# A change to a kernel

A Trainium2 kernel in raw Bass. Each change is traced through the code before it is run; then its result is given, and at the end why.

## The inputs

From the reference program:

~~~python
D_MODEL = 1024
BATCH = 1
SEQ = 256
DEPTH = 2
MEM_LEN = 256
D_FF = 2816
LN_EPS = 1e-5
RMS_EPS = 1e-6
ROPE_THETA = 10000.0
DEEPNORM_ALPHA = (2 * DEPTH) ** 0.25
DEEPNORM_BETA = (8 * DEPTH) ** -0.25
Q_BLOCK = 128
NEG_INF = -1e30
N_BRANCHES = 4
GMLP_CHUNK = 128
GMLP_GROUPS = 4
GMLP_WIDTH = 512
GMLP_GROUP_DIM = GMLP_WIDTH // GMLP_GROUPS
CONV_WIDTH = 512
CONV_K = 3
MLA_HEADS = 8
MLA_Q_RANK = 256
MLA_KV_RANK = 128
MLA_NOPE = 64
MLA_ROPE = 32
MLA_V = 64
NSA_HEADS = 8
NSA_KV_GROUPS = 2
NSA_HPG = NSA_HEADS // NSA_KV_GROUPS
NSA_DIM = 64
NSA_KV_WIDTH = NSA_KV_GROUPS * NSA_DIM
CMP_BLOCK = 32
CMP_STRIDE = 16
SLC_BLOCK = 64
SLC_TOPK = 8
WINDOW = 512
XATTN_HEADS = 4
XATTN_DIM = 128
IN_SPLITS = (GMLP_WIDTH, GMLP_WIDTH,
             CONV_WIDTH, CONV_WIDTH, CONV_WIDTH,
             MLA_Q_RANK, MLA_KV_RANK, MLA_ROPE,
             NSA_HEADS * NSA_DIM) + (NSA_KV_WIDTH,) * 6 + (NSA_HEADS * 3,) + (D_MODEL,) * N_BRANCHES
IN_WIDTH = sum(IN_SPLITS)
def setup_inputs(seed=0):
    out = dict(first_inputs(seed))
    for name, value in second_inputs(seed + 1).items():
        if name != "x":
            out[name + "_2"] = value
    return out
def setup_inputs(seed=0):
    import zlib
    import numpy as np
    out = dict(_drawn_inputs(seed))
    spreads = {}
    factors = {'b_in': 5.232,
     'gmlp_ln_g': 8.0,
     'gmlp_ln_b': 8.0,
     'gmlp_bs': 8.0,
     'mla_qnorm_g': 8.0,
     'mla_kvnorm_g': 8.0,
     'nsa_pe_k': 25.384,
     'nsa_pe_v': 8.0,
     'ple_norm_2': 14.339,
     'gla_gate_bias_2': 3.507,
     'gla_head_norm_2': 3.908,
     'lru_conv_b_2': 3.083,
     'lru_ba_2': 64.0,
     'lru_bx_2': 42.167,
     'hgrn_lb_logits_2': 8.0,
     'hgrn_head_norm_2': 2.842}
    for name, (base, spread) in spreads.items():
        noise = np.random.default_rng([zlib.crc32(name.encode()), seed]).standard_normal(out[name].shape)
        drawn = base * np.exp(spread * noise) if base else spread * noise
        out[name] = __import__('jax').numpy.asarray(drawn.astype(out[name].dtype))
    for name, factor in factors.items():
        out[name] = (out[name] * factor).astype(out[name].dtype)
    return out
~~~

## The kernel

This version passes the check below. Parts that the changes do not touch are left out, as marked.

~~~python
from contextlib import ExitStack
import numpy as np
import concourse.bass as bass
from concourse import mybir
P = 128
F32 = mybir.dt.float32
F32R = mybir.dt.float32r
BF16 = mybir.dt.bfloat16
ACT = mybir.ActivationFunctionType
ALU = mybir.AluOpType
AX = mybir.AxisListType
D = 1024
T = 256
DC = D // P
TT = T // P
FF = 2816
FC = FF // P
DEPTH = 2
ALPHA = float((2 * DEPTH) ** 0.25)
LN_EPS, RMS_EPS = 1e-5, 1e-6
N_CMP, CMP = 15, 16
NEG = -1e30
Z_QL, Z_KVL, Z_V, Z_KC, Z_VC, Z_MISC, Z_KS, Z_KW, Z_VS, Z_VW, Z_Q = 0, 2, 3, 7, 8, 9, 10, 11, 12, 13, 14
Z_CC, Z_CH, Z_CB, Z_U, Z_N = 18, 22, 26, 30, 34
Z_UP, UP_CHUNKS = 21, 14
Z_GATES = 4 * DC
# ... lines 27 to 29 left out
RING = 4
# ... lines 31 to 47 left out
    ffn = 3 * FC
    first = (2 * ffn + Z_N + 3 + Z_GATES + 4 * 4 + DC
             + 4 + 4 + 4 + 4)
# ... lines 51 to 77 left out
def tables():
# ... lines 79 to 117 left out
    after = (p[None] > p[:, None]) * NEG
# ... lines 119 to 122 left out
class Tally:
    def __init__(self):
        self.n, self.it, self.per = {}, None, {}
# ... lines 126 to 128 left out
    def up(self, key, k=1):
        self.n[key] = self.n.get(key, 0) + k
        return self.value(key)
    def enter(self, it, per):
        self.it, self.per, self.start = it, per, dict(self.n)
    def leave(self, trips):
        for key, k in self.per.items():
            grown = self.n.get(key, 0) - self.start.get(key, 0)
            assert grown == k, (key, grown, k)
            self.n[key] = self.start.get(key, 0) + k * trips
        grown = {k for k in self.n if self.n[k] != self.start.get(k, 0)}
        assert grown <= set(self.per), grown - set(self.per)
        self.it, self.per = None, {}
def build_program(nc, stream, small, table, masks, mix_w, mix_b, wcmp, x_in, mem_in, p_in, out):
# ... lines 143 to 146 left out
    with ctx:
        def sb(name, shape, dt=F32):
            return ctx.enter_context(nc.sbuf_tensor(name, shape, dt))
        def sem(name):
            return ctx.enter_context(nc.semaphore(name))
        raw = sb("raw", [P, RAW, 1024])
# ... lines 153 to 160 stand in the diff
        G = sb("G", [P, 2, DC, T])
        BH = sb("BH", [P, DC, T], F32R)
        BL = sb("BL", [P, DC, T], F32R)
# ... lines 164 to 175 left out
        S2 = sb("S2", [P, 512])
        S3 = sb("S3", [P, 512])
        S4 = sb("S4", [P, 512])
        EPS = sb("EPS", [P, 3])
# ... lines 180 to 185 left out
        KC = sb("KC", [P, 2, CMP])
        VCs = sb("VCs", [CMP, P])
        VCB = sb("VCB", [P, 4, P])
# ... lines 189 to 194 stand in the diff
        hi_done, lo_done, block_begun = sem("hi_done"), sem("lo_done"), sem("block_begun")
# ... lines 196 to 201 stand in the diff
        lam_abs, gate_abs, gate_ln, cum_ready, cum_exp, k_decayed = (sem("lam_abs"), sem("gate_abs"), sem("gate_ln"),
                                                                     sem("cum_ready"), sem("cum_exp"), sem("k_decayed"))
        lconv_done, lconv_hi, lconv_split = sem("lconv_done"), sem("lconv_hi"), sem("lconv_split")
        lru_arg, lru_a, lru_var, lru_sqrt = sem("lru_arg"), sem("lru_a"), sem("lru_var"), sem("lru_sqrt")
        gelu_arg, gelu_tanh, tanh_done = sem("gelu_arg"), sem("gelu_tanh"), sem("tanh_done")
        f_bounded, f_logged, states_done = sem("f_bounded"), sem("f_logged"), sem("states_done")
        o_squared, o_rstd = sem("o_squared"), sem("o_rstd")
        outs_scaled, outs_hi, outs_split = sem("outs_scaled"), sem("outs_hi"), sem("outs_split")
        act_step, dve_step = sem("act_step"), sem("dve_step")
        dve_act, dve_pe, act_dve, act_pe = sem("dve_act"), sem("dve_pe"), sem("act_dve"), sem("act_pe")
        scores_ready, pt_ready, o_ready, o_taken, y_ready = (sem("scores_ready"), sem("pt_ready"), sem("o_ready"),
                                                             sem("o_taken"), sem("y_ready"))
        out_stored, pool_const = sem("out_stored"), sem("pool_const")
        aside_ready, aside_taken = sem("aside_ready"), [sem(f"aside_taken{i}") for i in range(4)]
        lat_sq, lat_rstd, lat_scaled, lat_hi, lat_split = (sem("lat_sq"), sem("lat_rstd"), sem("lat_scaled"), sem("lat_hi"),
                                                           sem("lat_split"))
# ... lines 218 to 223 left out
        def col(name, i=0, k=1):
            a = cols[name][0]
            return SM[:, a + i:a + i + k]
# ... lines 227 to 229 left out
        ONES, IDF = tab("ones"), tab("ident")
# ... lines 231 to 238 left out
        HH, HL = BH, BL
        EB = M
        HID = W8
# ... lines 242 to 247 left out
        def nsa_unit(u):
# ... lines 249 to 251 left out
            return dict(q=Z[s, Z_Q + c, :], k=Z[s, k, :], v=lambda kt: VSW[:, 2 * br + kt, s], row=64 * g, width=64, c=c,
                        first=False, last=u % 4 == 3, opens=u % 4 == 0, gate=3 * (4 * g + c) + 1 + br, scale=0.125, full=False)
# ... lines 254 to 259 left out
        def _(sp):
# ... lines 261 to 277 left out
        def _(pool):
# ... lines 279 to 295 left out
        def _(pe):
            t = Tally()
            t.n.update(block=0, chunk=0)
            def claim():
                m = t.n["chunk"]
                t.up("chunk")
                b = m % RING
                if m >= RING:
                    pe.wait_ge(bank_taken[b], t.value(("round", b)))
                t.up(("round", b))
                return R[:, b, :]
# ... lines 307 to 310 left out
            def three(o, w, hi, lo, start, stop, begins=False, end=None):
                i = pe.matmul(o, wh[w], hi, start=start, stop=False, skip_group_check=True)
                if begins:
                    i.then_inc(block_begun, 1)
                pe.matmul(o, wh[w], lo, start=False, stop=False, skip_group_check=True)
# ... lines 316 to 322 stand in the diff
                    for k in range(k_tiles):
# ... lines 324 to 332 stand in the diff
                    outs.append(claim())
                for k in range(DC):
# ... lines 335 to 347 stand in the diff
                o = [claim(), claim()]
                for b in range(tiles // per):
                    s = weights()
                    for kk in range(per):
                        k = b * per + kk
                        for tt in range(TT):
# ... lines 354 to 361 left out
                            if last:
                                i.then_inc(chunk_ready, 1)
                    if between is not None:
                        between(b)
            def from_dve(k=1):
                pe.wait_ge(dve_pe, t.up(dve_pe, k))
            def from_act(k=1):
                pe.wait_ge(act_pe, t.up(act_pe, k))
            def taken(m):
                pe.wait_ge(bank_taken[m % RING], m // RING + 1)
            def split_ready(k):
# ... lines 373 to 381 left out
            def need(s, k=1):
                pe.wait_ge(s, t.up(s, k))
# ... lines 384 to 395 stand in the diff
                    for c in range(DC):
# ... lines 397 to 403 stand in the diff
                        up_pair()
                        down(j)
                    t.leave((FC - 2) // 4)
# ... lines 407 to 409 left out
            def stats(n, wait):
                o = claim()
                for c in range(n[0]):
                    wait(c)
                    i = pe.matmul(o[:, 0:T], ONES, n[1](c), start=c == 0, stop=c == n[0] - 1, skip_group_check=True)
                i.then_inc(chunk_ready, 1)
            def norm(n, src, mean, wait=None, centring=None, scaling=None):
                if mean:
                    stats((n, src), wait)
                if centring is not None:
                    centring()
                stats((n, lambda c: W8[:, c, :]), lambda c: from_act())
                if scaling is not None:
                    scaling()
            def scores(u, a):
                S = Y[:, u % 2, :]
                if a["full"]:
                    for tt in range(TT):
                        i = pe.matmul(S[:, tt * T:tt * T + T], a["q"][:, tt * P:tt * P + P], a["k"], start=True, stop=True,
                                      skip_group_check=True)
# ... lines 430 to 444 left out
            def values(u, a):
# ... lines 446 to 455 left out
                lo = 0 if a["full"] else P
# ... lines 457 to 699 left out
            def hgrn():
# ... lines 701 to 714 left out
                def outer(j):
                    copied_of("hgrn", f"kt{j}")
                    kv = [spare(f"kv{j}a"), spare(f"kv{j}b")]
                    for m in range(2):
                        for h in range(2):
                            for r in range(2):
                                a, w, k = slice(64 * r, 64 * r + 64), (2 * m + h) * P, (2 * m + h) * P
                                v = (2 * j + h) * P
                                i = pe.matmul(kv[r][:, w:w + P], KT[a, j, k:k + P], V[a, m, v:v + P], start=True, stop=True,
                                              skip_group_check=True)
                                if m == 1 and h == 1:
                                    i.then_inc(aside_ready, 1)
                def read(j):
# ... lines 728 to 730 left out
                    for h in range(2):
                        for n in range(4):
                            a, w = (2 * n + h) * P, h * T + n * 64
                            i = pe.matmul(o[:, w:w + 64], S[:, a:a + P], Z[:, 2 * j + h, n * 64:n * 64 + 64], start=True, stop=True,
                                          skip_group_check=True)
# ... lines 736 to 781 left out
                first = t.n["chunk"]
                together(3, BH, BL, piece_ready)
                for _ in range(DC - 3):
                    dense(BH, BL)
# ... lines 786 to 792 stand in the diff
                norm(DC, xs, True, lambda c: from_dve())
                first = mixer(l)
                from_dve()
                dense(BH, BL)
                def mem_keys():
                    dense(BH, BL)
                    dense(BH, BL)
                def mem_values():
                    dense(BH, BL)
# ... lines 802 to 819 stand in the diff
                        dense(BH[:, 2:4, :], BL[:, 2:4, :], k_tiles=2)
                norm(DC, None, False, scaling=project)
                together(2, XH, XL, split_ready)
# ... lines 823 to 827 left out
        def _(act):
            t = Tally()
            t.n.update(hi=0, chunk=0, begun=1)
            def split_next():
                n = t.n["hi"]
                if t.it is None and n >= NB:
                    return
                act.wait_ge(raw_landed[n % RAW], t.up(("raw", n % RAW), 16))
                if n >= SPLIT:
                    act.wait_ge(block_begun, t.up("begun"))
                t.up("hi")
                act.activation(wh[:, n % SPLIT, :], raw[:, n % RAW, :], ACT.Copy).then_inc(hi_done, 1)
            def step(i):
                i.then_inc(act_step, 1)
                act.wait_ge(act_step, t.up(act_step))
            def give_dve(i):
                i.then_inc(act_dve, 1)
                act.wait_ge(act_dve, t.up(act_dve))
            def give_pe(i):
                i.then_inc(act_pe, 1)
                act.wait_ge(act_pe, t.up(act_pe))
            def from_dve(k=1):
                act.wait_ge(dve_act, t.up(dve_act, k))
            def chunk():
                m = t.n["chunk"]
                act.wait_ge(chunk_ready, t.up("chunk"))
                t.up(("round", m % RING))
                return m, R[:, m % RING, :]
            def skip(k):
                for _ in range(k):
                    m = t.n["chunk"]
                    t.up("chunk")
                    t.up(("round", m % RING))
            def take(i, m, wait=True):
                i.then_inc(bank_taken[m % RING], 1)
                if wait:
                    act.wait_ge(bank_taken[m % RING], t.value(("round", m % RING)))
# ... lines 865 to 870 left out
            def need(s, k=1):
                act.wait_ge(s, t.up(s, k))
            def roots(stage, j, buffers):
                o = ready_of(stage, f"ss{j}")
# ... lines 875 to 885 stand in the diff
                    split_next()
# ... lines 887 to 892 stand in the diff
                        pair(j + 1)
                        split_next()
                    t.leave((FC - 2) // 4)
# ... lines 896 to 904 left out
            def norm(n, src, mean, scale, eps, bias, hi, keep=False, squared=None, made=None):
                act.preload_act_table_set("natural_log_exp_and_others")
                if mean:
                    skip(1)
                for c in range(n):
                    from_dve()
                    give_pe(act.activation(W8[:, c, :], src(c), ACT.Square))
                    if squared is not None:
                        squared(c)
                rstd(n, scale, eps)
                if not keep:
                    act.preload_act_table_set("exp_and_others")
                if hi is not None:
                    for c in range(n):
                        from_dve()
                        b = 0.0 if bias is None else bias(c)
                        give_dve(act.activation(hi[:, c, :], W8[:, c, :], ACT.Identity, bias=b))
                        if made is not None:
                            made(c)
            def softmax(u, a):
# ... lines 925 to 927 left out
                for tt in range(TT):
                    i = act.activation(PR[:, b, cuts[tt]:cuts[tt + 1]], S[:, cuts[tt]:cuts[tt + 1]], ACT.Exp, scale=a["scale"],
                                       bias=nm[:, b, tt:tt + 1], accum_out=ls[:, b, tt:tt + 1])
# ... lines 931 to 960 left out
                def up():
                    for _ in range(3):
                        split_next()
                    skip(8)
                    for j in range(4):
                        m, o = chunk()
                        act.activation(KM[0:64, 2 * j, :], o[0:64, 0:T], ACT.Copy)
                        take(act.activation(KM[64:128, 2 * j + 1, :], o[64:128, 0:T], ACT.Copy), m, wait=False)
                    for tt in range(TT):
                        m, o = chunk()
                        take(act.activation(VM[:, tt, :], o, ACT.Copy), m, wait=False)
                    o = ready("place")
                    act.activation(KM[64:128, 0:8:2, :], o[64:128, 0:T].unsqueeze(1).to_broadcast([64, 4, T]),
                                   ACT.Copy).then_inc(kv_up, 1)
                    took(act.activation(KM[0:64, 1:8:2, :], o[0:64, 0:T].unsqueeze(1).to_broadcast([64, 4, T]), ACT.Copy), "place")
# ... lines 976 to 1057 left out
            def cross():
                for tt in range(TT):
                    m, o = chunk()
                    take(act.activation(Z[:, 8 + 2 * tt:10 + 2 * tt, :].rearrange("p a t -> p (a t)"), o, ACT.Copy), m, wait=False)
# ... lines 1062 to 1069 left out
                for _ in range(4):
                    split_next()
                skip(DC)
# ... lines 1073 to 1079 stand in the diff
                    split_next()
                    plain(Z[:, z, :], scale)
                for j in range(4):
# ... lines 1083 to 1086 left out
                act.activation(BH[:, 0:4, :], Z[:, 22:26, :], ACT.Copy).then_inc(lconv_hi, 1)
# ... lines 1088 to 1091 left out
                act.activation(LC[:, 3, :], LC[:, 3, :], ACT.Ln, bias=EPS[:, 2:3]).then_inc(gate_ln, 1)
# ... lines 1093 to 1110 left out
                for j in range(8):
                    m, o = chunk()
                    take(act.activation(W8[:, j, :], o[:, 0:T], ACT.Tanh, scale=0.5, bias=LC[:, 1 + j // 4, j % 4:j % 4 + 1]), m,
                         wait=False)
# ... lines 1115 to 1135 left out
                def gate(j):
                    split_next()
                    m, o = chunk()
                    act.activation(M[:, 4 + j, :], o[:, 0:T], ACT.Tanh, scale=0.5).then_inc(tanh_done, 1)
# ... lines 1140 to 1142 left out
                act.activation(g, g, ACT.Tanh, scale=0.7978845608028654).then_inc(gelu_tanh, 1)
                for j in range(1, 4):
                    gate(j)
                piece_hi(0, flat(O[:, 0:2, :]))
                split_next()
# ... lines 1148 to 1157 stand in the diff
                def silu_part(c):
                    split_next()
                    m, o = chunk()
                    if c >= 8:
                        evicted(12 + c - 8)
                    act.activation(W8[:, c % 8, :], o[:, 0:T], ACT.Tanh, scale=0.5).then_inc(tanh_done, 1)
                def logs(b):
                    need(f_bounded)
                    v = W8[:, 4 * b:4 * b + 4, :]
                    act.activation(v, v, ACT.Ln).then_inc(f_logged, 1)
# ... lines 1168 to 1233 left out
                for c in range(16):
                    silu_part(c)
                    aside(c)
# ... lines 1237 to 1245 stand in the diff
                act.activation(IDB[:, :], IDF, ACT.Copy)
                give_pe(act.activation(CMSK[:, :, :].rearrange("p a b -> p (a b)"), Z[:, 1, P:T], ACT.Copy))
            split_next()
            for c in range(DC):
                act.wait_ge(x_landed[c // 4], 16)
                give_dve(act.activation(XH[:, c, :], X[:, c, :], ACT.Copy))
                if c == 3:
                    split_next()
# ... lines 1254 to 1263 stand in the diff
                act.dma_start(BSR, mix_b[l]).then_inc(mix_landed, 16)
                mixer(l)
# ... lines 1266 to 1290 stand in the diff
                def projected(c):
# ... lines 1292 to 1298 stand in the diff
                act.wait_ge(bank_taken[m % RING], t.value(("round", m % RING)))
                for c in range(DC):
                    split_next()
                    m, o = chunk()
                    take(act.activation(W8[:, c, :], o[:, 0:T], ACT.Tanh, scale=0.5), m)
                    act.sem_inc(act_dve, 1)
                    t.up(act_dve)
            norm(DC, xs, False, 1.0 / D, 1, None, None)
            for q in range(4):
                act.wait_ge(stored_ready, 2 * q + 2)
                act.dma_start(out[:, 2 * q:2 * q + 2, :], X[:, 2 * q:2 * q + 2, :]).then_inc(out_stored, 16)
            act.wait_ge(out_stored, 64)
        @block.vector
        def _(dve):
            t = Tally()
            t.n.update(chunk=0)
            def step(i):
                i.then_inc(dve_step, 1)
                dve.wait_ge(dve_step, t.up(dve_step))
            def give_act(i):
                i.then_inc(dve_act, 1)
                dve.wait_ge(dve_act, t.up(dve_act))
            def give_pe(i):
                i.then_inc(dve_pe, 1)
                dve.wait_ge(dve_pe, t.up(dve_pe))
            def from_act(k=1):
                dve.wait_ge(act_dve, t.up(act_dve, k))
            def chunk():
                m = t.n["chunk"]
                dve.wait_ge(chunk_ready, t.up("chunk"))
                t.up(("round", m % RING))
                return m, R[:, m % RING, :]
            def skip(k):
                for _ in range(k):
                    m = t.n["chunk"]
                    t.up("chunk")
                    t.up(("round", m % RING))
            def take(i, m):
                i.then_inc(bank_taken[m % RING], 1)
                dve.wait_ge(bank_taken[m % RING], t.value(("round", m % RING)))
            def taken():
# ... lines 1340 to 1365 stand in the diff
                return Y[:, n % 4, :]
            def took_of(i, stage, name):
# ... lines 1368 to 1370 left out
            def need(s, k=1):
                dve.wait_ge(s, t.up(s, k))
# ... lines 1373 to 1390 left out
                return Y[:, c // 2, (c % 2) * T:(c % 2) * T + T]
            def add_y(alpha, give):
                for c in range(DC):
# ... lines 1394 to 1406 stand in the diff
                y, v, w = S3[:, 0:width], S2[:, 0:width], S4[:, 0:width] if width > T else S4[:, T:T + width]
                take(ts_(v, o[:, 0:width], scale, eps, ALU.mult, ALU.add), m)
                step(tt_(w, y, y, ALU.mult))
                step(stt(w, w, -0.5, v, ALU.mult, ALU.mult))
                step(stt(y, w, 1.5, y, ALU.add, ALU.mult))
            def norm(n, src, mean, scale, eps, gain, bias, hi, lo, between=0, behind=0):
                if mean:
                    m, o = chunk()
                    for c in range(n):
# ... lines 1416 to 1418 left out
                        else:
                            take(i, m)
                            dve.sem_inc(dve_act, 1)
# ... lines 1422 to 1480 left out
            def mixer(l):
# ... lines 1482 to 1633 left out
                dve.sem_inc(dve_pe, 1)
# ... lines 1635 to 1642 left out
                for h in range(2):
                    v = slice(4 * h, 4 * h + 4)
                    from_act()
                    i = tt_(BL[:, v, :], G[:, 0, v, :], BH[:, v, :].bitcast(F32), ALU.subtract)
                give_pe(i)
            def cross():
# ... lines 1649 to 1655 stand in the diff
                    dve.wait_ge(bank_taken[(base + m) % RING], (base + m) // RING + 1)
                ready = lambda name: ready_of("gla", name)
                took = lambda i, name: took_of(i, "gla", name)
                lam, half_a, half_x, lam_e, gain = (LC[:, r, :] for r in range(5))
# ... lines 1660 to 1746 left out
                heads(1)
                piece_low(0, flat(O[:, 0:2, :]))
# ... lines 1749 to 1756 stand in the diff
                gain, total = LC[:, 4, 1:2], c8[:, 0:4, :].rearrange("p a b -> p (a b)")
                ts_(gain, col("hg_hn"), 0.25, None, ALU.mult)
                l0, l1 = col("lb0", 0, DC), col("lb1", 0, DC)
# ... lines 1760 to 1841 left out
                product(2)
                roots("hgrn", 3, ROOTS_H, o2(3), gain)
# ... lines 1844 to 1861 stand in the diff
                skip(1)
                norm(DC, xs, True, 1.0 / D, LN_EPS, lambda c: col(f"ln2_g{l}", c), lambda c: col(f"ln2_b{l}", c), XH, XL,
# ... lines 1864 to 1879 stand in the diff
                    from_act()
# ... lines 1881 to 1893 stand in the diff
                    skip(1)
                    from_act()
                    step(stt(M[:, c, :], W8[:, c, :], 1.0, M[:, c, :], ALU.add, ALU.mult))
                    give_act(stt(X[:, c, :], M[:, c, :], 0.5, X[:, c, :], ALU.mult, ALU.add))
            norm(DC, xs, False, 1.0 / D, RMS_EPS, lambda c: col("final_g", c), None, None, None)
def in_columns():
    at = np.cumsum([0, 512, 512, 512, 512, 512, 256, 128, 32, 512] + [128] * 6 + [24] + [D] * 4)
    u, v, cb, cc, ch, ql, kvl, kr, q, kc, vc, ks, vs, kw, vw, gt, ga = at[:17]
    run = lambda a, n: list(range(a, a + n))
# ... lines 1903 to 2033 left out
~~~

## The check

Each version is built for the chip and then run in the instruction-level simulator with its race detector on. The run must end, and the outputs must be finite and agree with the reference within bounds. A version can fail by a data race, a semaphore race, a deadlock, NaN or inf, wrong values, a read of memory that it has not written, or a refusal by the build. The simulator fills memory that was never written with NaN and refuses most reads of bytes that still belong to an earlier tile. The race detector takes semaphore waits and drains, with what follows from them, as order. Queue order serves between TensorE's matmuls and transposes, except in the row-tile case below; on another engine it does not order a compute instruction's write after an earlier compute instruction's read, whatever the distance. It also counts as data races, when nothing orders them, two engines on one PSUM bank and 32-partition quadrant, reads included; two matmuls from different row tiles of one tiling mode into one bank and quadrant; and two Pool instructions in which different Q7 cores both read or both write the same 16 partitions, the cores being counted from each operand's start partition. A wait on an engine's compute instruction covers its earlier compute instructions. Most reads of SBUF or PSUM bytes last written under another tensor's name are refused, padding included.

## Change 1, to the kernel above

~~~diff
--- before.py
+++ after.py
@@ -153,8 +153,9 @@
         wh = sb("wh", [P, SPLIT, 1024], F32R)
         wl = sb("wl", [P, SPLIT, 1024], F32R)
         X = sb("X", [P, DC, T])
-        XH = sb("XH", [P, DC, T], F32R)
-        XL = sb("XL", [P, DC, T], F32R)
+        XHB = sb("XHB", [P, DC, T + 2], F32R)
+        XLB = sb("XLB", [P, DC, T + 2], F32R)
+        XH, XL = XHB[:, :, 0:T], XLB[:, :, 0:T]
         W8 = sb("W8", [P, DC, T])
         M = sb("M", [P, DC, T])
         Z = sb("Z", [P, Z_N, T])
@@ -189,6 +190,7 @@
         c8 = sb("c8", [P, 6, 8])
         LB = sb("LB", [P, 3, DC])
         LC = sb("LC", [P, 5, 4])
+        BB = sb("BB", [P, 2, 2])
         Y = ctx.enter_context(nc.psum_tensor("Y", [P, 4, 512], F32))
         R = ctx.enter_context(nc.psum_tensor("R", [P, RING, 512], F32))
         raw_landed = [sem(f"raw_landed{i}") for i in range(RAW)]
@@ -196,6 +198,7 @@
         chunk_ready = sem("chunk_ready")
         bank_taken = [sem(f"bank_taken{i}") for i in range(RING)]
         small_landed, x_landed, wcmp_landed = sem("small_landed"), [sem("x_landed0"), sem("x_landed1")], sem("wcmp_landed")
+        mean_ready = sem("mean_ready")
         lb_shifted, lb_exp, stored_ready = sem("lb_shifted"), sem("lb_exp"), sem("stored_ready")
         mix_landed, in_landed = sem("mix_landed"), sem("in_landed")
         p_split = sem("p_split")
@@ -316,7 +319,7 @@
                 i = pe.matmul(o, wl[w], hi, start=False, stop=stop, skip_group_check=True)
                 if end is not None:
                     i.then_inc(end, 1)
-            def dense(hi, lo, k_tiles=DC, ready=None):
+            def dense(hi, lo, k_tiles=DC, ready=None, width=T):
                 s = weights()
                 for j in range(8 // k_tiles):
                     o = claim()
@@ -324,9 +327,9 @@
                         if ready is not None and j == 0:
                             ready(k)
                         a = (j * k_tiles + k) * P
-                        three(o[:, 0:T], (slice(None), s, slice(a, a + P)), hi[:, k, :], lo[:, k, :], k == 0,
+                        three(o[:, 0:width], (slice(None), s, slice(a, a + P)), hi[:, k, :], lo[:, k, :], k == 0,
                               k == k_tiles - 1, begins=j == 0 and k == 0, end=chunk_ready if k == k_tiles - 1 else None)
-            def together(n, hi, lo, ready):
+            def together(n, hi, lo, ready, width=T):
                 slots, outs = [], []
                 for _ in range(n):
                     slots.append(weights())
@@ -335,13 +338,13 @@
                     ready(k)
                     for j, (s, o) in enumerate(zip(slots, outs)):
                         w = (slice(None), s, slice(k * P, k * P + P))
-                        i = pe.matmul(o[:, 0:T], wh[w], hi[:, k, :], start=k == 0, stop=False, skip_group_check=True)
+                        i = pe.matmul(o[:, 0:width], wh[w], hi[:, k, :], start=k == 0, stop=False, skip_group_check=True)
                         if k == 0 and j == 0:
                             i.then_inc(block_begun, 1)
-                        i = pe.matmul(o[:, 0:T], wh[w], lo[:, k, :], start=False, stop=False, skip_group_check=True)
+                        i = pe.matmul(o[:, 0:width], wh[w], lo[:, k, :], start=False, stop=False, skip_group_check=True)
                         if k == DC - 1 and j > 0:
                             i.then_inc(block_begun, 1)
-                        i = pe.matmul(o[:, 0:T], wl[w], hi[:, k, :], start=False, stop=k == DC - 1, skip_group_check=True)
+                        i = pe.matmul(o[:, 0:width], wl[w], hi[:, k, :], start=False, stop=k == DC - 1, skip_group_check=True)
                         if k == DC - 1:
                             i.then_inc(chunk_ready, 1)
             def tokens_major(hi, lo, per=2, tiles=DC, between=None):
@@ -384,12 +387,20 @@
             def piece_ready(k):
                 if k % 2 == 0:
                     need(outs_split)
-            def ffn(ready):
+            def means(wait):
+                o = claim()
+                for c in range(DC):
+                    wait(c)
+                    i = pe.matmul(o[:, 0:T], ONES, X[:, c, :], start=c == 0, stop=c == DC - 1, skip_group_check=True)
+                i.then_inc(mean_ready, 1)
+                return o
+            def ffn(kind, sums=None):
+                hi, lo, width = (XHB, XLB, T + 2) if kind == "ln" else (XH, XL, T)
                 for b in range(4):
                     pe.matmul(Y[:, b, :], ZB[:, 0:P], ZB[:, :], start=True, stop=False, skip_group_check=True)
                 def up_pair():
-                    dense(XH, XL)
-                    dense(XH, XL)
+                    dense(hi, lo, width=width)
+                    dense(hi, lo, width=width)
                 def down(f, end=None):
                     from_dve()
                     s = weights()
@@ -397,7 +408,14 @@
                         three(Y[:, c // 2, (c % 2) * T:(c % 2) * T + T], (slice(None), s, slice(c * P, c * P + P)),
                               HH[:, f % 2, :], HL[:, f % 2, :], False, False, begins=c == 0,
                               end=end if c % 2 == 1 else None)
-                together(2, XH, XL, ready)
+                if kind == "rms":
+                    sums = claim()
+                together(2, hi, lo, split_ready, width)
+                if kind != "first":
+                    for c in range(DC):
+                        from_act()
+                        i = pe.matmul(sums[:, T:2 * T], ONES, W8[:, c, :], start=c == 0, stop=c == DC - 1, skip_group_check=True)
+                    i.then_inc(chunk_ready, 1)
                 with pe.Fori(0, (FC - 2) // 4) as it:
                     t.enter(it, {"block": BODY, "chunk": 8, dve_pe: 4, **{("round", b): 2 for b in range(RING)}})
                     for j in range(4):
@@ -786,7 +804,7 @@
                 return first
             pe.wait_ge(pool_const, 4)
             xs = lambda c: X[:, c, :]
-            ffn(split_ready)
+            ffn("first")
             pe.wait_ge(small_landed, 48)
             from_act()
             for l in range(DEPTH):
@@ -802,18 +820,16 @@
                     tokens_major(BH, BL)
                 norm(DC, xs, True, lambda c, f=first: taken(f + c), centring=mem_keys, scaling=mem_values)
                 first = cross()
-                norm(DC, xs, True, lambda c, f=first: taken(f + c))
-                ffn(split_ready)
-                norm(DC, xs, True, lambda c: from_dve())
+                ffn("ln", means(lambda c, f=first: taken(f + c)))
                 if l + 1 < DEPTH:
-                    ffn(split_ready)
+                    ffn("ln", means(lambda c: from_dve()))
+                else:
+                    norm(DC, xs, True, lambda c: from_dve())
             for l in range(DEPTH):
-                norm(DC, None, False)
-                ffn(split_ready)
+                ffn("rms")
                 norm(DC, None, False)
                 gla() if l == 0 else hgrn()
-                norm(DC, None, False)
-                ffn(split_ready)
+                ffn("rms")
                 def project():
                     pe.wait_ge(p_split, l + 1)
                     for _ in range(2):
@@ -875,11 +891,41 @@
                 v, y = buffers[j % 2]
                 step(act.activation(v[:, 0:512], o, ACT.Ln, scale=1.0 / 128 if stage == "gla" else 1.0 / 512, bias=EPS[:, 1:2]))
                 act.activation(y[:, 0:512], v[:, 0:512], ACT.Exp, scale=-0.5).then_inc(o_rstd, 1)
-            def ffn(late=None):
+            def piece(c, gain):
+                from_dve()
+                give_dve(act.activation(XH[:, c, :], X[:, c, :], ACT.Identity, scale=gain(c)))
+                give_pe(act.activation(W8[:, c, :], X[:, c, :], ACT.Square))
+            def pieces(gain, bias=None):
+                act.preload_act_table_set("natural_log_exp_and_others")
+                if bias is not None:
+                    give_dve(act.activation(XHB[:, :, T:T + 2], bias.unsqueeze(2).to_broadcast([P, DC, 2]), ACT.Copy))
+                for c in range(DC):
+                    piece(c, gain)
+            def last_splits(gain):
+                for c in range(DC - 1):
+                    split_next()
+                    if c == 0:
+                        act.preload_act_table_set("natural_log_exp_and_others")
+                    for p in {1: (0,), 2: (1, 2), 3: (3,), 4: (4,), 5: (5,), 6: (6, 7)}.get(c, ()):
+                        piece(p, gain)
+                skip(DC)
+            def late_root(eps):
+                m = t.n["chunk"]
+                act.wait_ge(chunk_ready, m + 3)
+                skip(1)
+                step(act.activation(S2[:, 0:T], R[:, m % RING, T:2 * T], ACT.Ln, scale=1.0 / D, bias=EPS[:, eps:eps + 1]))
+                give_dve(act.activation(S3[:, 0:T], S2[:, 0:T], ACT.Exp, scale=-0.5))
+                act.preload_act_table_set("exp_and_others")
+            def ffn(kind, late=None):
                 def hidden(j):
-                    m, o = chunk()
-                    give_dve(act.activation(EB[:, j % 2, :], o[:, 0:T], ACT.Tanh, scale=0.5))
-                    skip(1)
+                    if kind == "first":
+                        m, o = chunk()
+                        give_dve(act.activation(EB[:, j % 2, :], o[:, 0:T], ACT.Tanh, scale=0.5))
+                        skip(1)
+                    else:
+                        from_dve()
+                        give_dve(act.activation(EB[:, j % 2, :], M[:, 2 + j % 2, :], ACT.Tanh, scale=0.5))
+                        skip(2)
                 def pair(j):
                     split_next()
                     hidden(j)
@@ -887,6 +933,8 @@
                 pair(0)
                 per = {"hi": BODY, "chunk": 8, "begun": BODY, act_dve: 4, **{("round", b): 2 for b in range(RING)},
                        **{("raw", r): 32 for r in range(RAW)}}
+                if kind != "first":
+                    per[dve_act] = 4
                 with act.Fori(0, (FC - 2) // 4) as it:
                     t.enter(it, per)
                     for j in range(4):
@@ -1073,7 +1121,7 @@
             def piece_hi(j, src):
                 need(outs_scaled)
                 act.activation(flat(BH[:, 2 * j:2 * j + 2, :]), src, ACT.Copy).then_inc(outs_hi, 1)
-            def gla():
+            def gla(after):
                 c = mixer0_chunks()
                 base = t.n["chunk"]
                 def column(z, scale=1.0):
@@ -1148,10 +1196,8 @@
                 piece_hi(1, flat(Z[:, 18:20, :]))
                 piece_hi(2, flat(Z[:, 20:22, :]))
                 piece_hi(3, flat(O[:, 2:4, :]))
-                for _ in range(DC - 1):
-                    split_next()
-                skip(DC)
-            def hgrn():
+                last_splits(after)
+            def hgrn(after):
                 base = t.n["chunk"]
                 def evicted(m):
                     act.wait_ge(bank_taken[(base + m) % RING], (base + m) // RING + 1)
@@ -1237,9 +1283,7 @@
                 split_next()
                 piece_hi(2, flat(Z[:, 28:30, :]))
                 piece_hi(3, flat(Z[:, 30:32, :]))
-                for _ in range(DC - 1):
-                    split_next()
-                skip(DC)
+                last_splits(after)
             def constants():
                 act.wait_ge(small_landed, 48)
                 act.activation(CAUS[:, :], flat(Z[:, 0:2, :])[:, 0:3 * P], ACT.Copy)
@@ -1254,10 +1298,9 @@
             split_next()
             act.wait_ge(pool_const, 4)
             xs = lambda c: X[:, c, :]
-            ffn(constants)
+            ffn("first", constants)
             t.up(y_ready, 4)
             for l in range(DEPTH):
-                ln = lambda i: norm(DC, xs, True, 1.0 / D, 0, lambda c: col(f"ln{i}_b{l}", c), XH)
                 norm(DC, xs, True, 1.0 / D, 0, lambda c: col(f"ln1_b{l}", c), XH, keep=True)
                 act.dma_start(WC[:, :, :], wcmp[l]).then_inc(wcmp_landed, 16)
                 act.dma_start(WS[:, :, :], mix_w[l]).then_inc(mix_landed, 16)
@@ -1266,25 +1309,27 @@
                 mem_key(0)
                 norm(DC, xs, True, 1.0 / D, 0, lambda c: col(f"ln2_b{l}", c), XH, squared=mem_squared, made=mem_made)
                 cross()
-                ln(3)
-                ffn()
+                pieces(lambda c: col(f"ln3_g{l}", c), col(f"ln3_b{l}", 0, DC))
+                late_root(0)
+                ffn("ln")
                 t.up(y_ready, 4)
                 if l + 1 < DEPTH:
-                    ln(4)
+                    pieces(lambda c: col(f"ln4_g{l}", c), col(f"ln4_b{l}", 0, DC))
+                    late_root(0)
+                    ffn("ln")
+                    t.up(y_ready, 4)
                 else:
                     norm(DC, xs, True, 1.0 / D, 0, None, None)
-                if l + 1 < DEPTH:
-                    ffn()
-                    t.up(y_ready, 4)
             for l in range(DEPTH):
                 rms = lambda: norm(DC, xs, False, 1.0 / D, 1, None, XH)
-                rms()
-                ffn()
+                pieces(lambda c: col(f"ffn_g{l}_0", c))
+                late_root(1)
+                ffn("rms")
                 t.up(y_ready, 4)
                 rms()
-                gla() if l == 0 else hgrn()
-                rms()
+                (gla if l == 0 else hgrn)(lambda c: col(f"ffn_g{l}_1", c))
                 act.dma_start(G[:, 0, 0:2, :], p_in[l]).then_inc(in_landed, 16)
+                late_root(1)
                 def embed():
                     act.wait_ge(in_landed, t.up(in_landed, 16))
                     give_dve(act.activation(BH[:, 2:4, :], G[:, 0, 0:2, :], ACT.Copy))
@@ -1292,7 +1337,7 @@
                     if c % 4 == 0:
                         split_next()
                     plain(M[:, c, :])
-                ffn(embed)
+                ffn("rms", embed)
                 t.up(y_ready, 4)
                 norm(DC, xs, False, 1.0 / D, 1, None, XH, made=projected)
                 m = t.n["chunk"] - 1
@@ -1340,26 +1385,93 @@
                 m = t.n["chunk"] - 1
                 dve.wait_ge(bank_taken[m % RING], t.value(("round", m % RING)))
             tt_, ts_, stt = dve.tensor_tensor, dve.tensor_scalar, dve.scalar_tensor_tensor
-            def ffn(scale, late=None):
-                def hidden(j):
-                    b = j % 2
-                    e, h = EB[:, b, :], HID[:, b, :]
-                    from_act()
-                    m, o = chunk()
-                    take(stt(e, e, 1.0, o[:, 0:T], ALU.add, ALU.mult), m)
-                    m, o = chunk()
-                    take(stt(h, e, 0.5 * scale, o[:, 0:T], ALU.mult, ALU.mult), m)
-                    step(dve.tensor_copy(HH[:, b, :], h))
-                    give_pe(tt_(HL[:, b, :], h, HH[:, b, :].bitcast(F32), ALU.subtract))
+            def split_hidden(j):
+                h = HID[:, j % 2, :]
+                step(dve.tensor_copy(HH[:, j % 2, :], h))
+                give_pe(tt_(HL[:, j % 2, :], h, HH[:, j % 2, :].bitcast(F32), ALU.subtract))
+            def hidden_first(j):
+                e, h = EB[:, j % 2, :], HID[:, j % 2, :]
+                from_act()
+                m, o = chunk()
+                take(stt(e, e, 1.0, o[:, 0:T], ALU.add, ALU.mult), m)
+                m, o = chunk()
+                take(stt(h, e, 0.25, o[:, 0:T], ALU.mult, ALU.mult), m)
+                split_hidden(j)
+            def hidden_rms(j):
+                e, h, a, v = EB[:, j % 2, :], HID[:, j % 2, :], M[:, 2 + j % 2, :], HID[:, 2 + j % 2, :]
+                m, o = chunk()
+                give_act(tt_(a, o[:, 0:T], S3[:, 0:T], ALU.mult))
+                from_act()
+                take(stt(e, e, 1.0, o[:, 0:T], ALU.add, ALU.mult), m)
+                m, o = chunk()
+                take(tt_(v, o[:, 0:T], S4[:, 0:T], ALU.mult), m)
+                step(tt_(h, e, v, ALU.mult))
+                split_hidden(j)
+            def hidden_ln(j):
+                e, h, a, v = EB[:, j % 2, :], HID[:, j % 2, :], M[:, 2 + j % 2, :], HID[:, 2 + j % 2, :]
+                b1, b3 = BB[:, j % 2, 0:1], BB[:, j % 2, 1:2]
+                m, o = chunk()
+                tt_(a, o[:, 0:T], S3[:, 0:T], ALU.mult)
+                take(dve.tensor_copy(b1, o[:, T:T + 1]), m)
+                give_act(ts_(a, a, b1, None, ALU.add))
+                from_act()
+                step(stt(e, e, 1.0, a, ALU.add, ALU.mult))
+                m, o = chunk()
+                tt_(v, o[:, 0:T], S4[:, 0:T], ALU.mult)
+                take(ts_(b3, o[:, T:T + 1], 0.25, None, ALU.mult), m)
+                step(stt(h, v, b3, e, ALU.add, ALU.mult))
+                split_hidden(j)
+            def ffn(kind, late=None, gain=None, bias=None):
+                hidden = {"first": hidden_first, "rms": hidden_rms, "ln": hidden_ln}[kind]
+                def scaled(c):
+                    step(stt(X[:, c, :], X[:, c, :], gain(c), S3[:, 0:T], ALU.mult, ALU.mult))
+                    step(ts_(X[:, c, :], X[:, c, :], bias(c), None, ALU.add))
                 hidden(0)
-                with dve.Fori(0, (FC - 2) // 4) as it:
-                    t.enter(it, {"chunk": 8, dve_step: 4, dve_pe: 4, act_dve: 4, **{("round", b): 2 for b in range(RING)}})
-                    for j in range(4):
-                        hidden(j + 1)
-                    t.leave((FC - 2) // 4)
+                if kind == "ln":
+                    for j in range(1, FC - 1):
+                        hidden(j)
+                        if 2 <= j < 2 + DC:
+                            scaled(j - 2)
+                else:
+                    per = {"chunk": 8, dve_step: 4, dve_pe: 4, act_dve: 4, **{("round", b): 2 for b in range(RING)}}
+                    if kind == "rms":
+                        per[dve_act], per[dve_step] = 4, 8
+                    with dve.Fori(0, (FC - 2) // 4) as it:
+                        t.enter(it, per)
+                        for j in range(4):
+                            hidden(j + 1)
+                        t.leave((FC - 2) // 4)
                 if late is not None:
                     late()
                 hidden(FC - 1)
+            def piece_of_x(c, gain):
+                from_act()
+                give_pe(stt(XL[:, c, :], X[:, c, :], gain(c), XH[:, c, :].bitcast(F32), ALU.mult, ALU.subtract))
+            def late_root(eps):
+                from_act()
+                m = t.n["chunk"]
+                skip(1)
+                v, y, w, q = S2[:, 0:T], S3[:, 0:T], S4[:, T:2 * T], S4[:, 0:T]
+                take(ts_(v, R[:, m % RING, T:2 * T], 1.0 / D, eps, ALU.mult, ALU.add), m)
+                step(tt_(w, y, y, ALU.mult))
+                step(stt(w, w, -0.5, v, ALU.mult, ALU.mult))
+                step(stt(y, w, 1.5, y, ALU.add, ALU.mult))
+                if eps == RMS_EPS:
+                    step(stt(q, y, 0.25, y, ALU.mult, ALU.mult))
+                else:
+                    step(ts_(q, y, 0.25, None, ALU.mult))
+            def entry_ln(gain, bias):
+                from_act()
+                step(tt_(XLB[:, :, T:T + 2], bias.unsqueeze(2).to_broadcast([P, DC, 2]), XHB[:, :, T:T + 2].bitcast(F32),
+                         ALU.subtract))
+                m = t.n["chunk"]
+                need(mean_ready)
+                for c in range(DC):
+                    give_act(stt(X[:, c, :], R[:, m % RING, 0:T], -1.0 / D, X[:, c, :], ALU.mult, ALU.add))
+                    if c > 0:
+                        piece_of_x(c - 1, gain)
+                piece_of_x(DC - 1, gain)
+                late_root(LN_EPS)
             def ready_of(stage, name):
                 n = aside_number(stage, name)
                 dve.wait_ge(aside_ready, n + 1)
@@ -1394,13 +1506,17 @@
                     if c % 2 == 0:
                         dve.wait_ge(y_ready, t.up(y_ready))
                     give(stt(X[:, c, :], X[:, c, :], alpha, ybank(c), ALU.mult, ALU.add))
-            def add_chunks(alpha, signal_act=False):
+            def add_chunks(alpha, gain=None):
                 for c in range(DC):
                     m, o = chunk()
                     take(stt(X[:, c, :], X[:, c, :], alpha, o[:, 0:T], ALU.mult, ALU.add), m)
-                    if signal_act:
+                    if gain is not None:
                         dve.sem_inc(dve_act, 1)
                         t.up(dve_act)
+                        if c > 0:
+                            piece_of_x(c - 1, gain)
+                if gain is not None:
+                    piece_of_x(DC - 1, gain)
             def sharpen(scale, eps, width=T):
                 from_act()
                 m, o = chunk()
@@ -1649,7 +1765,7 @@
                 skip(4)
                 attention([cross_unit(h) for h in range(4)], lambda u: None)
                 split(BH[:, 0:4, :], BL[:, 0:4, :], O[:, :, :])
-            def gla():
+            def gla(after):
                 c = mixer0_chunks()
                 base = t.n["chunk"]
                 def evicted(m):
@@ -1749,8 +1865,8 @@
                 piece_low(1, flat(Z[:, 18:20, :]))
                 piece_low(2, flat(Z[:, 20:22, :]))
                 piece_low(3, flat(O[:, 2:4, :]))
-                add_chunks(1.0, signal_act=True)
-            def hgrn():
+                add_chunks(1.0, after)
+            def hgrn(after):
                 base = t.n["chunk"]
                 def evicted(m):
                     dve.wait_ge(bank_taken[(base + m) % RING], (base + m) // RING + 1)
@@ -1844,18 +1960,24 @@
                 product(3)
                 piece_low(2, o2(2))
                 piece_low(3, o2(3))
-                add_chunks(1.0, signal_act=True)
+                add_chunks(1.0, after)
             for c in range(DC):
                 dve.wait_ge(x_landed[c // 4], 16)
                 from_act()
                 give_pe(tt_(XL[:, c, :], X[:, c, :], XH[:, c, :].bitcast(F32), ALU.subtract))
             xs = lambda c: X[:, c, :]
-            ffn(0.5)
+            ffn("first")
             dve.wait_ge(small_landed, 48)
             for l in range(DEPTH):
                 ln = lambda i: norm(DC, xs, True, 1.0 / D, LN_EPS, lambda c: col(f"ln{i}_g{l}", c),
                                     lambda c: col(f"ln{i}_b{l}", c), XH, XL)
-                add_y(ALPHA, give_pe)
+                def late_ln_ffn(i):
+                    gain, bias = lambda c: col(f"ln{i}_g{l}", c), lambda c: col(f"ln{i}_b{l}", c)
+                    entry_ln(gain, col(f"ln{i}_b{l}", 0, DC))
+                    ffn("ln", gain=gain, bias=bias)
+                    add_y(ALPHA, give_pe)
+                if l == 0:
+                    add_y(ALPHA, give_pe)
                 ln(1)
                 mixer(l)
                 add_chunks(ALPHA)
@@ -1864,16 +1986,14 @@
                      between=2, behind=3)
                 cross()
                 add_chunks(ALPHA)
-                ln(3)
-                ffn(0.5)
-                add_y(ALPHA, give_pe)
+                late_ln_ffn(3)
                 if l + 1 < DEPTH:
-                    ln(4)
+                    late_ln_ffn(4)
                 else:
                     norm(DC, xs, True, 1.0 / D, LN_EPS, lambda c: col(f"ln4_g{l}", c), lambda c: col(f"ln4_b{l}", c), None, None)
-                if l + 1 < DEPTH:
-                    ffn(0.5)
             for l in range(DEPTH):
+                for c in range(DC):
+                    piece_of_x(c, lambda c: col(f"ffn_g{l}_0", c))
                 def rms(gain, behind=0):
                     norm(DC, xs, False, 1.0 / D, RMS_EPS, lambda c: col(gain, c), None, XH, XL, behind=behind)
                 def embed():
@@ -1881,13 +2001,13 @@
                     i = tt_(BL[:, 2:4, :], G[:, 0, 0:2, :], BH[:, 2:4, :].bitcast(F32), ALU.subtract)
                     i.then_inc(p_split, 1)
                     dve.wait_ge(p_split, l + 1)
-                rms(f"ffn_g{l}_0")
-                ffn(0.5)
+                late_root(RMS_EPS)
+                ffn("rms")
                 add_y(1.0, give_act)
                 rms(f"mix_g{l}")
-                gla() if l == 0 else hgrn()
-                rms(f"ffn_g{l}_1")
-                ffn(0.5, embed)
+                (gla if l == 0 else hgrn)(lambda c: col(f"ffn_g{l}_1", c))
+                late_root(RMS_EPS)
+                ffn("rms", embed)
                 add_y(1.0, give_act)
                 rms(f"ple_g{l}", behind=8)
                 for c in range(DC):
~~~

### Trace

1. The hunks, in order.
- XH and XL become views [P, 8, 256] of XHB and XLB [P, 8, 258]. BB [P, 2, 2] and `mean_ready` are new.
- PE: `dense` and `together` gain `width`. `means` signals `mean_ready`. `ffn(kind)` puts the sums of squares in columns 256:512 of a claimed R bank, after the first pair.
- ACT: `piece`, `pieces`, `last_splits` and `late_root` are new. `hidden` reads M slots 2 and 3 for the kinds "rms" and "ln".
- DVE: three `hidden` variants, `scaled`, `piece_of_x`, `late_root` and `entry_ln` are new. `add_chunks` interleaves pieces.
- The layer loops on all engines call these.

2. Algebra. For rms, S3 = r and S4[0:T] = 0.25·r². `hidden_rms` gives (1+tanh(r·o1/2))·o1·o3·0.25·r², which is silu(r·o1)·r·o3·0.5, the same factor as `0.5 * scale` with scale 0.5. For ln, a = r·o1 + b1, v = 0.25·r·o3, b3 = 0.25·o3's bias column, and h = (v+b3)·(1+tanh)·a. This also agrees. `scaled` later turns the centred X into X·g·r + b in trips j = 2..9, so all 8 slices are done before `add_y`.

3. Chunk numbers in "ln". `means` claims m with no `chunk_ready`, `together` claims m+1 and m+2 (two increments), and the sums add the third. The total is m+3. ACT waits `m + 3` and then does `skip(1)`. DVE reads R[m%4, 256:512] only after `from_act`, then `skip(1)` and `take`. All three engines advance by one. Rms also claims one chunk, then two. Chunk m+4 reuses bank m and waits for DVE's `take`.

4. Does PE write the squares into bank m while DVE still reads the means there? The square matmuls follow `together(..., split_ready)`, and XL slice 7 is given by `piece_of_x(7)`, after the last mean read. `split_ready` is left out, but its matmuls read XL and it already paired with one `give_pe` per slice. ACT and DVE reads of the bank are ordered by `give_dve`/`from_act`. `start=True` clears only written bits, as the Trainium skill's PSUM page states, so finished mean data stays; it has been read anyway.

5. Counters.
- Entry ln: ACT gives 1 bias + 8 pieces + 1 root = 10 on `act_dve`; DVE takes 1 + 8 + 1. DVE gives 8 on `dve_act`; ACT takes 8. PE takes 8 on `act_pe` for the squares.
- Rms loop, four hiddens: `dve_step` 2 each = 8, `dve_act` 4, `dve_pe` 4, `act_dve` 4, chunks 8. This matches `per`.
- First loop: `dve_step` 4. DVE's "ln" loop is unrolled, while ACT's Fori adds `dve_act` 4 per trip; 1 + 20 + 1 = 22 on both sides.
- `add_y` at loop top only for l = 0; later ones sit in `late_ln_ffn`. PE's means and norms right after an `add_y(ALPHA, give_pe)` take 8 `dve_pe` each time.

6. Does ACT's new wait before `pair(0)` starve PE of weights? `late_root` needs both blocks of `together` split. Before the first ffn ACT splits three (one, one at c == 3, one more). An ffn consumes 66; the printed splits are pair(0) 2 + 60, and a tail of lines 896 to 904 is left out. Keeping the three-block lead needs four tail splits, pair(21) included. Nothing printed contradicts that, and `last_splits` ends at the same lead: 7 splits cover d4..d7, f0, f1, f2.

7. `last_splits` against `add_chunks`. Take SPLIT = 4 as an example, the constant being left out. Split d5 needs d2 begun, then piece 0 needs DVE's chunk 0, ready after `together(3)`. DVE takes chunk 1, signals, and waits for piece 0. c=2: d6 needs d3 begun; pieces 1 and 2 follow, with DVE's chunk 2 released by piece 0. c=3: d7 needs d4 begun, whose bank came free with chunk 0; piece 3. c=6: f2 needs d7 begun, bank of d3 free; pieces 6 and 7. PE always has a split block and a free bank, so no cycle forms.

8. ACT's bias copy into XHB[:, :, 256:258] is issued before any `from_dve` of `entry_ln`. For ln4 at l = 0 the previous readers are the ln3 dense matmuls of width 258. ACT's `hidden(21)` proves only gate 21 (block 62) done, while up 21 (block 63) still reads these columns. The ordering must come from tail splits. With the lead of step 6, the last one is relative block 68, waiting for block 69−SPLIT begun. Any SPLIT up to 5 gives block 64 or later, which starts after 63; at 4 it is block 65. The condition rests on left-out lines, so it is the thinnest order here. DVE's XLB write follows `y_ready` and is safe. For ln3 the last readers lie a whole mixer back.

9. Other hazards on XH, XL and X. `piece(c)` overwrites XH[c] after `from_dve`. At layer start l = 1, ACT has passed `chunk()` for all eight gate chunks, so PE's XH reads are over. In `gla` and `hgrn` the output matmuls read BH and BL. X is centred only after `need(mean_ready)`, carried by PE's last reading matmul. `scaled` writes X after ACT's squares.

10. Scratch. M[2+b]: DVE rewrites it two hiddens later, after `from_act` for the earlier Tanh. EB[b]: ACT rewrites it after DVE's next signal. W8 slots 2 and 3 hold v only after `chunk_ready` m+3, so the squares are consumed. `tt_(a)` then `take(copy b1)` waits on the later instruction, which covers the earlier, before `ts_(a, a, b1)`. The same holds for v and b3. S4's halves 0:256 and 256:512 do not overlap. S2 and S3 are rewritten by ACT only after PE's sums, which follow DVE's pieces.

11. Legality and first writes. 258 fp32 columns are 1032 bytes, inside a 2 KiB bank. Bias columns of XHB and XLB are written before `piece_of_x(0)` lets PE start; widths of 256 never touch them. BB is written before its read in every hidden. Scale as a [P,1] pointer is legal per the Trainium skill's ScalarE page. Growth is 144 bytes per partition. The p_in DMA into G moves ahead of the root, but piece 7 already waited for DVE's last output chunk.

12. Weighing: counts, banks and algebra agree. The riskiest new access is the ACT bias copy of step 8, expected to be closed by the tail `split_next` waits on `block_begun`. The second is ACT's early wait in `late_root`, closed by the three-block lead. The forecast is a pass, with doubt from left-out lines.

Verdict before the run: it passes the check (chance of passing: 77 in 100).

### Result

The version passed the check. It also gave the right result on a Trainium2 chip.

## Why change 1 passed

A near version failed with a data race:

~~~text
RaceCondition: Single-core race (core 0)
WRITE(XHB) without proper synchronization with prior op READ(XHB) which is PE instruction #16503, but this WRITE is only synchronized with PE instructions through #16476.
Prior Instruction I-11483 :  PE Matmult out=[dt.float32@R_set+1536:[[2048, 128], [1, 256]]] in=[dt.float32r@XHB_set:[[2064, 128], [1, 256]], dt.float32r@wl_set+1024:[[4096, 128], [1, 128]]] start_tensor_calc=False stop_tensor_calc=False tile_size=(128, 128) tile_position=(0, 0) 
[cut]
~~~

From that version to this one:

~~~diff
--- before.py
+++ after.py
@@ -1323,6 +1323,5 @@
             for l in range(DEPTH):
                 rms = lambda: norm(DC, xs, False, 1.0 / D, 1, None, XH)
-                if l == 0:
-                    pieces(lambda c: col("ffn_g0_0", c))
+                pieces(lambda c: col(f"ffn_g{l}_0", c))
                 late_root(1)
                 ffn("rms")
@@ -1350,9 +1349,4 @@
                     act.sem_inc(act_dve, 1)
                     t.up(act_dve)
-                    if l + 1 < DEPTH and c > 0:
-                        piece(c - 1, lambda c: col(f"ffn_g{l + 1}_0", c))
-                if l + 1 < DEPTH:
-                    piece(DC - 1, lambda c: col(f"ffn_g{l + 1}_0", c))
-                    act.preload_act_table_set("natural_log_exp_and_others")
             norm(DC, xs, False, 1.0 / D, 1, None, None)
             for q in range(4):
@@ -1998,7 +1992,7 @@
                 else:
                     norm(DC, xs, True, 1.0 / D, LN_EPS, lambda c: col(f"ln4_g{l}", c), lambda c: col(f"ln4_b{l}", c), None, None)
-            for c in range(DC):
-                piece_of_x(c, lambda c: col("ffn_g0_0", c))
             for l in range(DEPTH):
+                for c in range(DC):
+                    piece_of_x(c, lambda c: col(f"ffn_g{l}_0", c))
                 def rms(gain, behind=0):
                     norm(DC, xs, False, 1.0 / D, RMS_EPS, lambda c: col(gain, c), None, XH, XL, behind=behind)
@@ -2022,8 +2016,4 @@
                     step(stt(M[:, c, :], W8[:, c, :], 1.0, M[:, c, :], ALU.add, ALU.mult))
                     give_act(stt(X[:, c, :], M[:, c, :], 0.5, X[:, c, :], ALU.mult, ALU.add))
-                    if l + 1 < DEPTH and c > 0:
-                        piece_of_x(c - 1, lambda c: col(f"ffn_g{l + 1}_0", c))
-                if l + 1 < DEPTH:
-                    piece_of_x(DC - 1, lambda c: col(f"ffn_g{l + 1}_0", c))
             norm(DC, xs, False, 1.0 / D, RMS_EPS, lambda c: col("final_g", c), None, None, None)
 def in_columns():
~~~

The easiest break is ACT overwriting XH for the next FFN while PE still multiplies the old XH for the gate chunks. Each gate chunk reads all eight slices. `piece(c)` writes `XH[:, c, :]`, and its `from_dve()` proves only that DVE has finished one X slice.

In this version `pieces(lambda c: col(f"ffn_g{l}_0", c))` opens the layer. It follows the whole `for c in range(DC)` loop, whose `m, o = chunk()` waits `chunk_ready` for each gate chunk. The last wait covers every PE read of XH. DVE's `piece_of_x` likewise stands after its gate loop.

The near version called `piece(c - 1, ...)` under `c > 0` inside that loop, so XH slice 0 was written after gate chunk 1, with later gate matmuls still to read it. The message says this: ACT was ordered through PE #16476 while #16503 reads `XHB_set` at slice 0. The gap of 27 is likely one 24-matmul chunk plus the third matmul of the next, which is the `wl` times `hi` product at k = 0; the printed `wl_set` operand and the false start and stop flags fit. The message does not name the writer; `piece(0)` is likely.

The deciding rule is the check's: a write must be ordered after another engine's earlier read of the same bytes by semaphore waits and drains, with what follows from them.

The trace in hindsight. The forecast was right. Step 9 decided it: "At layer start l = 1, ACT has passed `chunk()` for all eight gate chunks, so PE's XH reads are over" is exactly the protection that the near version lacked. It is given only a sentence, while step 12 ranks the bias copy as riskiest.

The counts recompute: 10 on `act_dve`, 22 on `dve_act`, 8 on `dve_step` per rms trip, 144 bytes of growth. 

Steps 4, 6 and 8 rested partly on left-out lines (`split_ready`, the tail splits, SPLIT), and step 7 assumed SPLIT = 4. The pass settles those doubts for the simulator, and the chip run gave the right result.

To carry over. When the next phase's operand slices are written early, inside a loop whose matmuls each read every slice of that operand, check that the writer has waited on the last of those matmuls, not on the one that releases the current chunk.
